# A change to a kernel

A Trainium2 kernel in raw Bass. Each change is traced through the code before it is run; then its result is given, and at the end why.

## The inputs

From the reference program:

~~~python
D_MODEL = 1024
BATCH = 1
SEQ = 256
DEPTH = 1
D_FF = 2816
HEAD_DIM = 64
NSA_HEADS = 8
NSA_KV_GROUPS = 2
NSA_HPG = NSA_HEADS // NSA_KV_GROUPS
CMP_BLOCK = 32
CMP_STRIDE = 16
CMP_HIDDEN = 256
SEL_BLOCK = 64
SEL_TOP_N = 16
SEL_Q_BLOCK = 64
WINDOW = 512
WIN_Q_BLOCK = 128
FOX_HEADS = 8
FOX_Q_BLOCK = 128
MEM_LEN = 256
MEM_HEADS = 4
MEM_HEAD_DIM = D_MODEL // MEM_HEADS
NUM_BUCKETS = 32
MAX_DISTANCE = 128
RMS_EPS = 1e-6
NEG_INF = -1e30
FORCE_BONUS = 1e4
NSA_Q = NSA_HEADS * HEAD_DIM
NSA_KV = NSA_KV_GROUPS * HEAD_DIM
FOX_W = FOX_HEADS * HEAD_DIM
IN_SPLITS = (NSA_Q, NSA_KV, NSA_KV, NSA_KV, NSA_KV, NSA_KV, NSA_KV, 3 * NSA_HEADS,
             FOX_W, FOX_W, FOX_W, FOX_HEADS, D_MODEL, D_MODEL)
IN_WIDTH = NSA_Q + 6 * NSA_KV + 3 * NSA_HEADS + 3 * FOX_W + FOX_HEADS + 2 * D_MODEL
DEPTH_2 = 2
N_A_LAYERS = DEPTH_2 // 2
N_B_LAYERS = DEPTH_2 - N_A_LAYERS
RWKV_HEADS = D_MODEL // HEAD_DIM
GN_EPS = 64e-5
N_Q_HEADS = D_MODEL // HEAD_DIM
N_KV_HEADS = 2
def setup_inputs(seed=0):
    out = dict(first_inputs(seed))
    for name, value in second_inputs(seed + 1).items():
        if name != "x":
            out[name + "_2"] = value
    return out
def setup_inputs(seed=0):
    import zlib
    import numpy as np
    out = dict(_drawn_inputs(seed))
    spreads = {}
    factors = {'ffn1_norm': 4.266,
     'mix_norm': 4.044,
     'cmp_pos_k': 4.257,
     'mem_q_norm': 8.0,
     'mem_kv_norm': 8.0,
     'ffn2_norm': 5.422,
     'ln_mix_2': 2.677,
     'a_w1_2': 8.0,
     'a_w2_2': 8.0,
     'a_gn_g_2': 5.337,
     'a_gn_b_2': 4.672,
     'kv_norm_2': 8.0,
     'k_gain_2': 8.0,
     'b_q_gain_2': 8.0,
     'b_sinks_2': 45.44}
    for name, (base, spread) in spreads.items():
        noise = np.random.default_rng([zlib.crc32(name.encode()), seed]).standard_normal(out[name].shape)
        drawn = base * np.exp(spread * noise) if base else spread * noise
        out[name] = __import__('jax').numpy.asarray(drawn.astype(out[name].dtype))
    for name, factor in factors.items():
        out[name] = (out[name] * factor).astype(out[name].dtype)
    return out
~~~

## The kernel

This version passes the check below. Parts that the changes do not touch are left out, as marked.

~~~python
from contextlib import ExitStack
import numpy as np
import concourse.bass as bass
from concourse import mybir
P = 128
SEQ = 256
TT = SEQ // P
D = 1024
KC = D // P
HD = 64
D_FF = 2816
D_FF2 = 4 * D
# ... lines 13 to 15 left out
CMP_STRIDE, CMP_BLOCK = 16, 32
# ... lines 17 to 20 left out
PAIRS = RH // 2
# ... lines 22 to 46 left out
FIRST = {}
# ... lines 48 to 68 left out
    out, at = {}, 0
# ... lines 70 to 79 left out
    def one(self, n=1):
        self.total += n
        return self.handle, n
    def at(self, k):
        assert self.base + k > 0
        return self.handle, self.base + k
    def mark(self):
        self.marked = self.total
    def since(self, k):
        assert self.marked + k > 0
        return self.handle, self.marked + k
# ... lines 91 to 102 left out
def build(nc, a, out):
    ctx = ExitStack()
    with ctx:
# ... lines 106 to 108 left out
        def sig(name):
            if name not in signals:
                signals[name] = Signal(ctx.enter_context(nc.semaphore(name)))
            return signals[name]
# ... lines 113 to 124 left out
        e.sig, e.sb, e.stage, e.pair, e.over = sig, sb, stage, pair, over
        e.ring = sb(ctx, "ring", [P, RING, TILE])
        e.x = sb(ctx, "x_sb", [P, KC, SEQ])
        e.sq = sb(ctx, "squares", [P, KC, SEQ])
        e.hT = pair(ctx, "hT", [P, KC, SEQ])
        e.spare = tuple(over("spare", part, [P, KC, SEQ]) for part in e.hT)
        e.scale = sb(ctx, "token_scale", [P, SEQ])
# ... lines 132 to 136 left out
        e.small = sb(ctx, "small_sb", [P, SMALL_N])
        e.ps = ctx.enter_context(nc.psum_tensor("ps", [P, 8, 512], F32))
# ... lines 139 to 142 left out
        e.tile_done = Signal(ctx.enter_context(nc.semaphore("tile_done")))
# ... lines 144 to 150 left out
        with ExitStack() as swa:
            kvT = e.pair(swa, "kvT", [P, KC, SEQ])
# ... lines 153 to 156 left out
def small(e, name):
    lo, hi = SMALL_AT[name]
    return e.small[:, lo:hi]
# ... lines 160 to 175 left out
def multiplied(e, eng, g, half=1):
    eng.wait_ge(e.tile_done.handle, 2 * g + half + 1)
# ... lines 178 to 180 left out
    tile, before = CUT[n // 2], n - SPLIT
    return (before < 0 or 2 * CUT[before // 2] + before % 2 < done) and (
        tile - RING not in RAW or 2 * (tile - RING) + 1 < done)
def heads_before(e, act, g):
    heads_after(e, act, 2 * g - 1)
def rests_before(e, dve, g):
    rests_after(e, dve, 2 * g - 1)
def heads_after(e, act, done):
    while may_split(e.hi_issued, done):
        n = e.hi_issued
        tile, before = CUT[n // 2], n - SPLIT
        if n % 2 == 0:
            act.wait_ge(e.loaded[tile % RING].handle, 16 * (tile // RING + 1))
        if before >= 0:
            multiplied(e, act, CUT[before // 2], before % 2)
        act.activation(e.w_hi[:, n % SPLIT, :], e.ring[:, tile % RING, span(n % 2, HALF)],
                       ACT.Copy).then_inc(e.tile_hi.handle, 1)
        e.hi_issued += 1
def rests_after(e, dve, done):
    while may_split(e.lo_issued, done):
        n = e.lo_issued
        dve.wait_ge(e.tile_hi.handle, n + 1)
        dve.tensor_tensor(e.w_lo[:, n % SPLIT, :], e.ring[:, CUT[n // 2] % RING, span(n % 2, HALF)],
                          e.w_hi[:, n % SPLIT, :].bitcast(F32), ALU.subtract).then_inc(e.tile_lo.handle, 1)
        e.lo_issued += 1
def split_before(e, eng, g):
    (heads_before if eng is e.nc.scalar else rests_before)(e, eng, g)
def tile_after(e, eng, g):
    split_before(e, eng, g + 1)
    multiplied(e, eng, g)
def arrived(e, pe, g, half):
    n = 2 * place_in_cut(g) + half
    pe.wait_ge(e.tile_lo.handle, n + 1)
    return e.w_hi[:, n % SPLIT, :], e.w_lo[:, n % SPLIT, :]
def chunks_of(pair):
    return tuple(part.rearrange("p (k n) -> p k n", k=KC) for part in pair)
# ... lines 217 to 222 left out
def product(pe, out, left, right, start, stop):
    pe.matmul(out, left[0], right[0], start=start, stop=False)
    pe.matmul(out, left[0], right[1], start=False, stop=False)
    return pe.matmul(out, left[1], right[0], start=False, stop=stop)
def keep_busy(e, pe, n, bank):
    ident = const(e, "ident")
    for _ in range(n):
        pe.matmul(e.ps[:, bank, 0:P], ident, ident, start=True, stop=True)
def cut(pair, *index):
    return tuple(part[index] for part in pair)
ALL = slice(None)
def span(n, width):
    return slice(n * width, (n + 1) * width)
def col_to_T(e, pe, g, src, bank, arrives=None, between=None):
    for m in range(2):
        w = chunks_of(arrived(e, pe, g, m))
        for k in range(KC):
            if arrives and m == 0:
                arrives(e, pe, k)
            mm = product(pe, e.ps[:, bank, span(m, SEQ)], cut(w, ALL, k, ALL), cut(src, ALL, k, ALL),
                         k == 0, k == KC - 1)
        mm.then_inc(*e.tile_done.one())
        if between and m == 0:
            between()
# ... lines 247 to 255 left out
def row_to_T(e, pe, g, src, k0, first, last):
# ... lines 257 to 259 left out
    if last:
# ... lines 261 to 266 left out
        mm.then_inc(*e.tile_done.one(2))
        return
    for k in range(2):
# ... lines 270 to 272 left out
        mm.then_inc(*e.tile_done.one())
def split_scaled(e, act, dve, factor, dst, tmp, whole=None):
    turned, scaled, headed = e.sig("x_turned"), e.sig("x_scaled"), e.sig("x_hi_ready")
    def place(n):
        t, half = n // 2, n % 2
        return ALL, slice(4 * half, 4 * half + 4), span(t, P)
    if act is not None:
        for n in range(4):
            act.wait_ge(*scaled.at(n + 1))
            act.activation(dst[0][place(n)], tmp[:, n], ACT.Copy).then_inc(*headed.one())
# ... lines 283 to 300 left out
    def vector(self, program):
        program(self.nc.vector)
# ... lines 303 to 312 left out
def two(b):
    return slice(2 * b, 2 * b + 2)
def wait_for_added(e, eng, b):
    eng.wait_ge(*e.sig("residual_added").since(b + 1))
def add_to_residual(e, dve, b, scale, last_tile):
    if b < 3:
        dve.wait_ge(*e.sig("acc_ready").since(b + 1))
    else:
        multiplied(e, dve, last_tile)
    xs = e.x[:, two(b), :].rearrange("p m n -> p (m n)")
    if scale == 1.0:
        x = dve.tensor_tensor(xs, e.ps[:, 4 + b, :], xs, ALU.add)
# ... lines 325 to 365 stand in the diff
    mm.then_inc(*e.sig("sums_done").one())
def scale_inverse(e, dve, bank):
    dve.wait_ge(*e.sig("sums_done").at(1))
    dve.tensor_scalar(e.norm[:, 0, :], e.ps[:, bank, 0:TT], 1.0 / D, RMS_EPS, ALU.mult, ALU.add).then_inc(
# ... lines 370 to 378 left out
        mm = pe.matmul(e.ps[:, bank, span(t, P)], e.norm[:, 2, t:t + 1].to_broadcast([P, P]), const(e, "ident"),
                       start=True, stop=True)
    mm.then_inc(*e.sig("scale_spread").one())
def scale_copy(e, act, bank):
    act.wait_ge(*e.sig("scale_spread").at(1))
    act.activation(e.scale[:, :], e.ps[:, bank, 0:SEQ], ACT.Copy).then_inc(*e.sig("scale_ready").one())
# ... lines 385 to 388 left out
def ffn_stage(e, section, width, gated, scale, outs):
# ... lines 390 to 392 left out
    per = 3 if gated else 2
    g0 = FIRST[section]
    depth = 3
    act_done, whole_ready, hi_ready, hidden_ready, scaled, chain = (
        e.sig(x) for x in ("gate_ready", "hidden_whole_ready", "hidden_hi_ready", "hidden_ready", "gate_scaled", "dve_step"))
    hT = e.hT
    def up_tile(j, which):
        return g0 + (per - 1) * j + max(j - LAG, 0) + which
    def down_tile(j):
        return g0 + (per - 1) * min(j + LAG + 1, steps) + j
    end = down_tile(steps - 1)
    with Open(nc) as block, ExitStack() as stack:
        hid = e.pair(stack, "hidden", [P, depth * 2, SEQ])
        whole = e.sb(stack, f"hidden_whole{nc.next_id()}", [P, 2, 2 * SEQ])
        tmp = e.sb(stack, f"gate{nc.next_id()}", [P, 2, 2 * SEQ])
        def slot(part, j):
            at = 2 * (j % depth)
            return part[:, at:at + 2, :].rearrange("p m n -> p (m n)")
# ... lines 411 to 419 stand in the diff
                pe.wait_ge(*hidden_ready.at(j + 1))
                row_to_T(e, pe, down_tile(j), hid, 2 * (j % depth), j == 0, j == steps - 1)
            for j in range(steps):
# ... lines 423 to 431 stand in the diff
                if j >= LAG:
                    down(j - LAG)
            mark_tail(e)
            for j in range(steps - LAG, steps):
# ... lines 436 to 441 stand in the diff
                if gated:
                    heads_before(e, act, up_tile(j, 0) + 1)
# ... lines 444 to 452 left out
                act.activation(slot(hid[0], j), whole[:, j % 2, :], ACT.Copy).then_inc(*hi_ready.one())
                if j + 1 < steps:
                    heads_before(e, act, up_tile(j + 1, 0))
            heads_after(e, act, 2 * end)
# ... lines 457 to 469 stand in the diff
                if gated:
                    rests_before(e, dve, up_tile(j, 0) + 1)
                    multiplied(e, dve, up_tile(j, 0))
# ... lines 473 to 492 left out
                dve.tensor_tensor(slot(hid[1], j), both, slot(hid[0], j).bitcast(F32),
                                  ALU.subtract).then_inc(*hidden_ready.one())
                if j + 1 < steps:
                    rests_before(e, dve, up_tile(j + 1, 0))
            rests_after(e, dve, 2 * end)
            if section == "ffn1":
                dve.wait_ge(*e.sig("shared_loaded").since(64))
            tail_vector(e, dve, scale, outs, end)
            rests_after(e, dve, 2 * end + 2)
# ... lines 502 to 509 stand in the diff
        scale_spread(self.e, pe, self.bank)
    def scalar(self, act):
        scale_root(self.e, act)
# ... lines 513 to 518 stand in the diff
    g0 = FIRST[section]
    with Open(e.nc) as block:
        @block.sync
        def _(sp):
            feed(e, sp, g0 + 4)
        @block.tensor
        def _(pe):
            mark_tail(e)
            for i in range(4):
                row_to_T(e, pe, g0 + i, src, 2 * i, i == 0, i == 3)
        @block.scalar
        def _(act):
            for i in range(4):
                heads_before(e, act, g0 + i)
# ... lines 533 to 540 stand in the diff
                rests_before(e, dve, g0 + i)
                if beside and i == 1:
                    beside.vector(dve)
            rests_after(e, dve, 2 * (g0 + 3))
            tail_vector(e, dve, 1.0, outs, g0 + 3)
            rests_after(e, dve, 2 * (g0 + 4))
def squares_twice(e, act):
    gained = e.spare[0]
    for n in range(4):
# ... lines 550 to 553 left out
        x.then_inc(*e.sig("squared").one())
def load_stage(e):
# ... lines 556 to 560 left out
    with Open(nc) as block:
        mark_tail(e)
        @block.sync
        def _(sp):
            a = e.a
            lo, hi = SMALL_AT["ffn1_norm"]
            for b in range(4):
                sp.dma_start(e.x[:, two(b), :], a.x[:, two(b), :]).then_inc(*e.x_loaded[b].one(16))
                if b == 0:
                    sp.dma_start(e.small[:, lo:hi], a.small[:, lo:hi]).then_inc(*first.one(16))
            sp.dma_start(e.const[:, 0:P], a.const[:, 0:P]).then_inc(*e.sig("ident_loaded").one(16))
            feed(e, sp, 2 - RING)
            sp.dma_start(e.small[:, hi:], a.small[:, hi:]).then_inc(*rest.one(16))
# ... lines 574 to 578 left out
        def _(pool):
            pool.memset(e.ones[:, :], 1.0).then_inc(*e.sig("ones_made").one())
        @block.scalar
        def _(act):
# ... lines 583 to 594 stand in the diff
            pe.wait_ge(*e.sig("ones_made").at(1))
            pe.wait_ge(*e.sig("ident_loaded").at(16))
            keep_busy(e, pe, 24, 0)
def store_stage(e):
    e.stage()
    stored = e.sig("stored")
    with Open(e.nc) as block:
        @block.sync
        def _(sp):
            for b in range(4):
                wait_for_added(e, sp, b)
                sp.dma_start(e.out[:, two(b), :], e.x[:, two(b), :]).then_inc(*stored.one(16))
            sp.wait_ge(*stored.at(64))
# ... lines 608 to 610 left out
def attention_stage(e, units, fillers=(), hT=None, wide=False):
# ... lines 612 to 620 left out
    with nc.Block() as block, ExitStack() as stack:
# ... lines 622 to 631 left out
            def _(sp):
                feed(e, sp, last_tile + 1)
# ... lines 634 to 673 left out
        def _(act):
            for step in range(n + 2):
                if step < n:
                    act.wait_ge(*max_ready.at(step + 1))
                    st = stat[:, step % 2]
                    for lane in range(4):
                        x = act.activation(lanes(step)[:, lane], lanes(step)[:, lane], ACT.Exp,
                                           bias=st[:, 0, lane:lane + 1], accum_out=st[:, 1, lane:lane + 1])
# ... lines 682 to 684 left out
                if step < len(fillers):
                    g, dst = fillers[step]
# ... lines 687 to 689 left out
                if u >= 0:
# ... lines 691 to 694 left out
                    src = e.ps[:, 4:6, :].rearrange("p b n -> p (b n)")[:, 0:width]
                    act.activation(pT[:, u % 2, 0:width], src, ACT.Copy).then_inc(*copied.one())
        @block.vector
        def _(dve):
            link = Chain(dve, dve_chain)
            for step in range(n + 3):
                if step < n:
# ... lines 702 to 713 left out
                    else:
                        link.done(dve.tensor_reduce(st[:, 0, :], lanes(step), AX, ALU.max))
                        two = lambda v: v.rearrange("p (g c) -> p g c", g=2)
# ... lines 717 to 743 left out
def mixer_section(e):
    nc = e.nc
    with ExitStack() as stack:
        m, memory = Parts(), Parts()
        e.bias = e.sb(stack, "bias", [P, HEADS, SEQ])
# ... lines 749 to 758 left out
        outs = e.sb(stack, "o_parts", [P, 16, SEQ], F32R)
# ... lines 760 to 775 left out
        memory.raw, memory.sq = e.sq, queries
# ... lines 777 to 790 left out
class BiasRow:
# ... lines 792 to 805 left out
    def vector(self, dve, bank):
        dve.wait_ge(*self.table_done.at(1))
        dve.tensor_copy(self.row[:, :], self.e.ps[0:HEADS, bank, :]).then_inc(*self.copied.one())
# ... lines 809 to 811 left out
    def load_back(self, act):
        act.wait_ge(*self.stored.at(16))
        act.dma_start(self.e.bias[:, :, :], bass.AP(self.e.f_dram.tensor, 0, [[1, P], [512, HEADS], [1, SEQ]])).then_inc(
            *self.e.bias_back.one(16))
def mixer_projections(e, m):
    e.stage()
    nc = e.nc
    g = FIRST["mix"]
    evacuated = [e.sig("act_evacuated"), e.sig("dve_evacuated")]
    pairs_ready = e.sig("cmp_pairs_ready")
    scales = RowScale(e, 7)
    s = HD ** -0.5
    natural = {4: m.vsw[:, :, :], 9: m.vf[:, :, 0:256], 10: m.vf[:, :, 256:512]}
    turned = {1: (m.q[:, 0:2, :], s), 2: (m.q[:, 2:4, :], s), 3: (m.ksw[:, :, :], 1.0), 5: (m.qf[:, 0:2, :], s),
              6: (m.qf[:, 2:4, :], s), 7: (m.kf[:, 0:2, :], 1.0), 8: (m.kf[:, 2:4, :], 1.0)}
    N = 11
    with nc.Block() as block, ExitStack() as stack:
        bias = BiasRow(e, stack)
        @block.sync
# ... lines 831 to 848 stand in the diff
                    pe.wait_ge(*evacuated[0 if n - 8 in natural else 1].at({8: 1, 9: 2, 10: 3}[n]))
# ... lines 850 to 864 stand in the diff
                if n in natural:
                    multiplied(e, act, g + n)
                    for t in range(TT):
                        x = act.activation(natural[n][:, t, :], e.ps[:, n % 8, span(t, 256)], ACT.Copy,
                                           scale=e.norm[:, 2, t:t + 1])
# ... lines 870 to 886 stand in the diff
                    dve.scalar_tensor_tensor(out=dst, in0=halves_of(e.ps[:, n % 8, :]), scalar=factor, in1=scale_pairs(e),
                                             op0=ALU.mult, op1=ALU.mult).then_inc(*evacuated[1].one())
def misc_stage(e, m):
# ... lines 890 to 892 left out
        e.sig(x) for x in ("gate_logits_ready", "logits_copied", "forget_logits_ready", "forget_z_ready", "forget_exp_done",
                           "forget_ln_in", "forget_ln_done", "dve_step", "act_step"))
# ... lines 895 to 897 left out
    with nc.Block() as block, ExitStack() as stack:
        @block.sync
        def _(sp):
            feed(e, sp, FIRST["gate_first"] + 1)
# ... lines 902 to 920 left out
        def _(dve):
# ... lines 922 to 932 left out
            dve.tensor_scalar(z, e.ps[0:HEADS, 0, 0:SEQ], small(e, "b_forget")[0:HEADS, :], None,
                              ALU.add).then_inc(*z_ready.one())
            dve.wait_ge(*exp_done.at(1))
            dve.tensor_scalar(work, work, 1.0, None, ALU.add).then_inc(*ln_ready.one())
# ... lines 937 to 943 left out
            end, ahead = CMP_BLOCK - 1, (P - CMP_BLOCK) // CMP_STRIDE + 1
# ... lines 945 to 964 left out
def compress_stage(e, m):
    e.stage()
    nc = e.nc
    g0 = FIRST["cmp"]
# ... lines 969 to 975 left out
    with nc.Block() as block, ExitStack() as stack:
# ... lines 977 to 983 left out
        def _(sp):
            feed(e, sp, g0 + 4 + FILLERS)
# ... lines 986 to 1059 left out
        def _(dve):
            link = Chain(dve, chain)
            for kind in range(2):
                pos = small(e, "pos_k" if kind == 0 else "pos_v")
                for half in range(2):
                    src = m.pairs_kv[kind][:, :, 16 * half:16 * half + 240].rearrange("p g (c s) -> p s g c", s=16)[:, 0:16:2]
# ... lines 1066 to 1117 left out
def nsa_unit(e, m, t, i):
# ... lines 1119 to 1130 left out
    def values(pe, pT, out):
        lasts = []
        for g in range(GROUPS):
            dst = out[g * HD:(g + 1) * HD, 0:P]
# ... lines 1135 to 1151 left out
    keys, _ = keys_of(t)
# ... lines 1153 to 1178 left out
def up_stage(e, m, memory):
    e.stage()
    nc = e.nc
    g0 = FIRST["up"]
# ... lines 1183 to 1185 left out
    with nc.Block() as block, ExitStack() as stack:
# ... lines 1187 to 1189 left out
        def _(sp):
            sp.dma_start(memory.raw[:, :, :], e.a.mem).then_inc(*memory.loaded.one(16))
            feed(e, sp, g0 + 4)
        @block.gpsimd
        def _(pool):
            for n in range(4):
                for half in range(2):
                    at = 8 * half + 2 * n
                    pool.tensor_tensor(m.ab[:, at:at + 2, :], m.ab[:, at:at + 2, :], scale_pairs(e),
                                       ALU.mult).then_inc(*gate_scaled.one())
        @block.scalar
        def _(act):
            heads_before(e, act, g0 + 1)
            for n in range(4):
                for half in range(2):
                    v = flat(m.ab[:, 8 * half + 2 * n:8 * half + 2 * n + 2, :])
                    act.wait_ge(*gate_scaled.at(2 * n + half + 1))
                    act.activation(v, v, ACT.Sigmoid).then_inc(*sig_done.one())
            for n in range(4):
                heads_before(e, act, g0 + n + 1)
                act.wait_ge(*y_done.at(n + 1))
                act.activation(flat(m.y[0][:, 2 * n:2 * n + 2, :]), y[:, n % 2, :], ACT.Copy).then_inc(*headed.one())
        @block.tensor
        def _(pe):
            for n in range(4):
                if n >= 2:
                    pe.wait_ge(*y_done.at(n - 1))
                for mt in range(2):
                    w = chunks_of(arrived(e, pe, g0 + n, mt))
                    for which, src in enumerate((m.o_nsa, m.o_fox)):
                        for k in range(4):
                            mm = product(pe, e.ps[:, 2 * (n % 2) + which, span(mt, SEQ)],
                                         cut(w, ALL, 4 * which + k, ALL), cut(src, ALL, k, ALL), k == 0, k == 3)
                    mm.then_inc(*e.tile_done.one())
        @block.vector
        def _(dve):
# ... lines 1226 to 1230 left out
            for n in range(4):
# ... lines 1232 to 1238 left out
                dve.tensor_tensor(y[:, n % 2, :], y[:, n % 2, :], part[:, n % 2, :], ALU.add).then_inc(*y_done.one())
            rest(3)
class MemoryInput:
    def __init__(self, e, memory):
        self.e, self.memory = e, memory
        self.headed, self.squared, self.ready = (e.sig(x) for x in ("mem_hi_ready", "mem_squared", "mem_ready"))
        for signal in (self.squared, self.ready):
            signal.mark()
    def scalar(self, act):
        act.wait_ge(self.memory.loaded.handle, 16)
        for b in range(4):
            for k in (2 * b, 2 * b + 1):
                x = act.activation(self.memory.T[0][:, k, :], self.memory.raw[:, k, :], ACT.Copy,
                                   scale=small(self.e, "mem_kv_norm")[:, k:k + 1])
            x.then_inc(*self.headed.one())
        for b in range(4):
            act.activation(self.memory.sq[:, two(b), :], self.memory.raw[:, two(b), :], ACT.Square).then_inc(*self.squared.one())
    def vector(self, dve):
        for b in range(4):
            dve.wait_ge(*self.headed.at(b + 1))
            for k in (2 * b, 2 * b + 1):
                x = dve.scalar_tensor_tensor(out=self.memory.T[1][:, k, :], in0=self.memory.raw[:, k, :],
                                             scalar=small(self.e, "mem_kv_norm")[:, k:k + 1],
                                             in1=self.memory.T[0][:, k, :].bitcast(F32), op0=ALU.mult, op1=ALU.subtract)
        x.then_inc(*self.ready.one())
def memory_projections(e, memory):
    squared, ready = (e.sig(x) for x in ("mem_squared", "mem_ready"))
# ... lines 1266 to 1268 left out
    sums, mean, root, inverse, spread, spread_copied = (
        e.sig(x) for x in ("mem_sums_done", "mem_mean_ready", "mem_root_ready", "mem_inverse_ready", "mem_scale_spread",
                           "mem_scale_ready"))
    g = FIRST["memk"]
    flat = lambda v: v.rearrange("p m n -> p (m n)")
    query_scale = e.sig("query_scale_ready")
    with nc.Block() as block:
# ... lines 1276 to 1284 stand in the diff
                pe.wait_ge(*squared.since(4))
                wait_for_added(e, pe, 3)
                for t in range(TT):
                    for k in range(KC):
                        mm = pe.matmul(e.ps[:, 7, t:t + 1], memory.sq[:, k, span(t, P)], e.ones[:, 0:1],
                                       start=(k == 0), stop=(k == KC - 1))
                mm.then_inc(*sums.one())
            pe.wait_ge(*ready.since(1))
            for n in range(12):
                if n == 0:
# ... lines 1295 to 1299 left out
                    mm.then_inc(*spread.one())
# ... lines 1301 to 1315 left out
        def _(act):
            act.wait_ge(*mean.at(1))
            act.activation(e.norm[:, 4, :], e.norm[:, 0, :], ACT.Sqrt).then_inc(*root.one())
            act.wait_ge(*spread.at(1))
            act.activation(memory.scale[:, :], e.ps[:, 7, 0:SEQ], ACT.Copy).then_inc(*spread_copied.one())
            for n in range(12):
                heads_before(e, act, g + n + 1)
                if 4 <= n < 8:
                    multiplied(e, act, g + n)
                    for t in range(TT):
                        x = act.activation(memory.vm[:, t, span(n - 4, 256)], e.ps[:, n, span(t, 256)], ACT.Copy,
                                           scale=e.norm[:, 5, t:t + 1])
# ... lines 1328 to 1330 left out
                if n >= 8:
                    multiplied(e, act, g + n)
# ... lines 1333 to 1338 stand in the diff
            dve.reciprocal(e.norm[:, 5, :], e.norm[:, 4, :]).then_inc(*inverse.one())
            for n in range(12):
                rests_before(e, dve, g + n + 1)
# ... lines 1342 to 1393 left out
        w.before, w.cum, w.ep = big(stack, "before", "cum", "ep")
# ... lines 1395 to 1406 left out
def rwkv_norm_tensor(e, w, pe):
    gained = e.spare[0]
    sums, spread = e.sig("sums_done"), e.sig("scale_spread")
# ... lines 1410 to 1412 left out
        for which, src in enumerate((e.sq, gained)):
# ... lines 1414 to 1419 left out
    for which in range(2):
# ... lines 1421 to 1450 left out
def rwkv_projections(e, w):
# ... lines 1452 to 1454 left out
        e.sig(x) for x in ("token_shift_ready", "xs_ready", "x_hi_ready", "mixed_ready", "act_evacuated",
                           "lora_in_done", "lora_hidden_ready", "lora_out_done", "lora_out_copied", "load0"))
# ... lines 1457 to 1461 left out
    with nc.Block() as block:
        @block.sync
        def _(sp):
            sp.dma_start(w.g2_tail[:, :], e.a.g2_tail).then_inc(*tail_loaded.one(16))
            feed(e, sp, g_lora + 2)
# ... lines 1467 to 1505 left out
        def _(pe):
# ... lines 1507 to 1546 left out
            for mt in range(KC):
                dst = e.ps[:, mt // 2, (mt % 2) * SEQ:(mt % 2 + 1) * SEQ]
# ... lines 1549 to 1604 left out
    before, cum, ep, em = w.before, w.cum, w.ep, w.em
    AR2 = w.AR[:, :, :, :, :].rearrange("p m c w n -> p (m c w n)")
    sq = AR2[:, 0:2048].rearrange("p (m n) -> p m n", m=KC)
# ... lines 1608 to 1611 left out
    mid, end, late = (w.zscale[:, n] for n in range(3))
# ... lines 1613 to 1660 left out
        def _(pool):
            pool.memset(all2(before), 1.0).then_inc(*ones.one())
            pool.wait_ge(*ones.at(1))
            pool.memset(chunked_(before)[:, :, 0:1], 0.0).then_inc(*restarts.one())
        @block.scalar
        def _(act):
            act.activation(all2(w.ldT), all2(w.ldT), ACT.Copy, scale=-float(np.exp(-0.5))).then_inc(*logs.one())
            act.wait_ge(*kk_ready.at(1))
            act.activation(sq, w.bT[:, :, :], ACT.Square).then_inc(*squared.one())
            act.wait_ge(*sums_done.at(1))
            act.activation(inv[:, 0, :], e.ps[0:RH, 0, 0:SEQ], ACT.Sqrt).then_inc(*root.one())
            act.wait_ge(*cum_ready.at(1))
            act.activation(all2(ep), all2(cum), ACT.Exp).then_inc(*exps.one())
            act.activation(all2(em), all2(cum), ACT.Exp, scale=-1.0).then_inc(*exps.one())
            act.wait_ge(*scale_in.at(1))
            act.activation(w.zscale[:, 3, :, 0], late[:, :, 0], ACT.Exp)
            act.wait_ge(*prev_ready.at(1))
            act.activation(all2(before), all2(before), ACT.Exp).then_inc(*exps.one())
# ... lines 1679 to 1730 left out
        def _(pool):
            pool.memset(v.full.rearrange("p s n -> p (s n)"), 0.0)
            pool.memset(v.turned[0:BLK, :, BLK:2 * BLK], 0.0).then_inc(*cleared.one())
# ... lines 1734 to 1886 left out
    half = base
    while half < BLK:
        for at in range(0, BLK, 2 * half):
# ... lines 1890 to 1901 left out
def rwkv_halves(e, w):
# ... lines 1903 to 1908 left out
        e.sig(x) for x in ("gram_k_done", "gram_kept", "rhs_done", "rhs_copied", "u_done", "u_copied", "y_done", "y_copied",
                           "state_done", "state_ready", "load0", "dve_step"))
# ... lines 1911 to 1922 left out
    with nc.Block() as block, ExitStack() as stack:
# ... lines 1924 to 1926 left out
        def _(sp):
            lo, hi = ROWS_AT["gn_g"][0], ROWS_AT["gn_b"][1]
            sp.dma_start(flat(w.cum), e.a.rows[:, lo:hi]).then_inc(*loaded.one(16))
            sp.wait_ge(*loaded.at(16))
        @block.gpsimd
        def _(pool):
            for par in range(2):
                x = pool.memset(Z[par * HD:(par + 1) * HD, :, span(1 - par, HD)], 0.0)
            x.then_inc(*empty.one())
# ... lines 1936 to 2007 left out
        def _(act):
            copy = lambda dst, src: act.activation(dst, src, ACT.Copy)
            for n in range(1, N + 3):
# ... lines 2011 to 2020 left out
                if 0 <= n - 3:
                    t, pair = place(n - 3)
                    if not t:
                        act.wait_ge(*z_done.at(n - 2))
                        for par in range(2):
                            ch = slice(par * HD, (par + 1) * HD)
                            x = act.activation(Z[ch, pair, span(par, HD)], e.ps[ch, 7, span(par, HD)], ACT.Copy,
                                               scale=w.zscale[ch, 3, pair, 0:1])
# ... lines 2029 to 2049 left out
def rwkv_group_norm(e, w, dst):
    e.stage()
    (centred, squared, var_ready, root, y_ready, turned, chain) = (
        e.sig(x) for x in ("y_centred", "squares_summed", "mean_ready", "root_ready", "x_normed", "x_turned", "dve_step"))
# ... lines 2054 to 2057 left out
    gain = flat(w.cum)[:, 0:D]
    with e.nc.Block() as block, ExitStack() as stack:
# ... lines 2060 to 2064 left out
        def _(dve):
# ... lines 2066 to 2069 left out
            dve.tensor_tensor(y, y, over(1), ALU.subtract).then_inc(*centred.one())
            dve.wait_ge(*squared.at(1))
            link.done(dve.tensor_reduce(st[:, 2, :], heads(w.em), AX, ALU.add))
            dve.tensor_scalar(st[:, 2, :], st[:, 2, :], 1.0 / HD, GN_EPS, ALU.mult, ALU.add).then_inc(*var_ready.one())
# ... lines 2074 to 2076 left out
            for t in range(TT):
                link.done(dve.tensor_tensor(tokens(w.before)[:, t], tokens(w.before)[:, t], gain, ALU.mult))
                dve.tensor_tensor(tokens(w.before)[:, t], tokens(w.before)[:, t], tokens(w.ep)[:, t], ALU.add).then_inc(*y_ready.one())
            split_scaled(e, None, dve, gate, dst, tmp)
        @block.scalar
        def _(act):
            act.wait_ge(*centred.at(1))
            act.activation(flat(w.em), flat(w.before), ACT.Square).then_inc(*squared.one())
            act.wait_ge(*var_ready.at(1))
            act.activation(st[:, 3, :], st[:, 2, :], ACT.Sqrt).then_inc(*root.one())
            split_scaled(e, act, None, gate, dst, tmp)
        @block.tensor
        def _(pe):
            keep_busy(e, pe, 12, 0)
            for n in range(4):
                t, half = n // 2, n % 2
                pe.wait_ge(*y_ready.at(t + 1))
                for k in range(4):
                    tr = pe.transpose(e.ps[:, n, k * P:(k + 1) * P],
                                      tokens(w.before)[:, t, (4 * half + k) * P:(4 * half + k + 1) * P], const(e, "ident"))
                tr.then_inc(*turned.one())
def heads_of_v(w):
    return w.v[:, :, :].rearrange("p t (h d) -> p (t h) d", d=HD)
def swa_section(e, kvT):
    with ExitStack() as stack:
# ... lines 2102 to 2106 left out
        swa_projections(e, s, kvT)
        attention_stage(e, [swa_unit(e, s, t, j) for t in range(TT) for j in range(4)])
        out_stage(e, "wo2", s.o, [("ln_mlp1", e.hT)])
def swa_projections(e, s, kvT):
    e.stage()
    g_kv, g_q = FIRST["kv"], FIRST["wq"]
    (raw, squared, sums_done, mean_done, root, inv_ready, spread, sinks_loaded, chain) = (
        e.sig(x) for x in ("qk_copied", "qk_squared", "qk_sums_done", "qk_mean_ready", "qk_root_ready", "qk_inverse_ready",
                           "qk_inverse_spread", "load0", "dve_step"))
    head_sum = const(e, "head_sum").rearrange("p (m n) -> p m n", m=PAIRS)
    head_back = const(e, "head_back").rearrange("p (m n) -> p m n", m=PAIRS)
    flat = lambda v: v.rearrange("p m n -> p (m n)")
    with e.nc.Block() as block, ExitStack() as stack:
        sq = e.sb(stack, "qk_squares", [P, PAIRS + 1, SEQ])
# ... lines 2121 to 2129 stand in the diff
            multiplied(e, sp, g_kv - 1)
            sp.dma_start(s.sinks[:, :], e.a.rows[:, slice(*ROWS_AT["sinks"])]).then_inc(*sinks_loaded.one(16))
            feed(e, sp, g_q + 4)
# ... lines 2133 to 2153 stand in the diff
                if pair % 2 == 0:
                    pe.wait_ge(*squared.at(pair // 2 + 2))
                mm = pe.matmul(e.ps[0:RH, 6, 0:SEQ], head_sum[:, pair, :], sq[:, pair, :], start=(pair == 0), stop=(pair == PAIRS - 1))
# ... lines 2157 to 2160 left out
            for n in range(PAIRS + 1):
                which = 1 if n == PAIRS else 0
                mm = pe.matmul(e.ps[:, n // 2, n % 2 * SEQ:(n % 2 + 1) * SEQ], head_back[0:RH, n % PAIRS, :],
                               inv[:, 2, which, :], start=True, stop=True)
                if n % 2 or n == PAIRS:
# ... lines 2166 to 2173 stand in the diff
                x = act.activation(s.v[:, t, :], e.ps[:, 5, span(t, P)], ACT.Copy, scale=e.norm[:, 2, t:t + 1])
            x.then_inc(*raw.one())
            for n in range(4):
                tile_after(e, act, g_q + n)
                act.activation(flat(s.q[:, 2 * n:2 * n + 2, :]), e.ps[:, 1 + n, :], ACT.Copy).then_inc(*raw.one())
                act.activation(flat(sq[:, 2 * n:2 * n + 2, :]), e.ps[:, 1 + n, :], ACT.Square).then_inc(*squared.one())
            act.wait_ge(*mean_done.at(1))
            act.activation(inv[:, 1], inv[:, 0], ACT.Sqrt).then_inc(*root.one())
# ... lines 2182 to 2188 stand in the diff
            dve.wait_ge(*sums_done.at(1))
            for which in range(2):
                x = dve.scalar_tensor_tensor(out=inv[:, 0, which, :], in0=e.ps[0:RH, 6 + which, 0:SEQ], scalar=1.0 / HD,
                                             in1=square[:, :], op0=ALU.mult, op1=ALU.mult)
            link.done(x)
            dve.tensor_scalar(inv[:, 0], inv[:, 0], RMS_EPS, None, ALU.add).then_inc(*mean_done.one())
# ... lines 2195 to 2200 left out
            for b in range(5):
                dve.wait_ge(*spread.at(b + 1))
# ... lines 2203 to 2236 left out
    for at in range(0, len(columns), 256):
        yield w[:, columns[at:at + 256]].reshape(KC, P, 2, P).transpose(1, 2, 0, 3).reshape(P, TILE)
def row_tiles(w):
    for at in range(0, w.shape[0], 256):
# ... lines 2241 to 2248 left out
    half = n_heads // 2
# ... lines 2250 to 2263 left out
    at, start = {}, 0
# ... lines 2265 to 2267 left out
        at[name] = np.arange(start, start + width)
# ... lines 2269 to 2274 left out
        for half in range(2):
# ... lines 2276 to 2298 left out
def lay_out_small(i, misc):
    two = lambda v: np.concatenate([v, v])[:, None]
# ... lines 2301 to 2323 left out
        for half in range(2):
# ... lines 2325 to 2362 left out
    a.x, a.mem, a.stream, a.small, a.const = (aps[n] for n in ("x", "mem", "stream", "small", "const"))
# ... lines 2364 to 2368 left out
~~~

## The check

Each version is built for the chip and then run in the instruction-level simulator with its race detector on. The run must end, and the outputs must be finite and agree with the reference within bounds. A version can fail by a data race, a semaphore race, a deadlock, NaN or inf, wrong values, a read of memory that it has not written, or a refusal by the build. The simulator fills memory that was never written with NaN and refuses most reads of bytes that still belong to an earlier tile.

## Change 1, to the kernel above

~~~diff
--- before.py
+++ after.py
@@ -325,41 +325,62 @@
     else:
         x = dve.scalar_tensor_tensor(out=xs, in0=e.ps[:, 4 + b, :], scalar=scale, in1=xs, op0=ALU.mult, op1=ALU.add)
     x.then_inc(*e.sig("residual_added").one())
-def rest_of_gained(e, dve, b, outs):
-    dve.wait_ge(*e.sig("x_hi_ready").since(b + 1))
-    for gain, dst in outs:
-        for k in (2 * b, 2 * b + 1):
-            x = dve.scalar_tensor_tensor(out=dst[1][:, k, :], in0=e.x[:, k, :], scalar=small(e, gain)[:, k:k + 1],
-                                         in1=dst[0][:, k, :].bitcast(F32), op0=ALU.mult, op1=ALU.subtract)
+def rest_of_gained(e, dve, b, out):
+    gain, dst = out
+    for k in (2 * b, 2 * b + 1):
+        x = dve.scalar_tensor_tensor(out=dst[1][:, k, :], in0=e.x[:, k, :], scalar=small(e, gain)[:, k:k + 1],
+                                     in1=dst[0][:, k, :].bitcast(F32), op0=ALU.mult, op1=ALU.subtract)
     x.then_inc(*e.sig("x_ready").one())
 def tail_vector(e, dve, scale, outs, last_tile):
     for n in range(6 if outs else 4):
         if n < 4:
             add_to_residual(e, dve, n, scale, last_tile)
         if outs and n >= 2:
-            rest_of_gained(e, dve, n - 2, outs)
-def tail_scalar(e, act, outs, wait=wait_for_added):
-    for n in range(5):
-        if n < 4:
-            wait(e, act, n)
-            for gain, dst in outs:
-                for k in (2 * n, 2 * n + 1):
-                    x = act.activation(dst[0][:, k, :], e.x[:, k, :], ACT.Copy, scale=small(e, gain)[:, k:k + 1])
-            x.then_inc(*e.sig("x_hi_ready").one())
-        if n >= 1:
-            act.activation(e.sq[:, two(n - 1), :], e.x[:, two(n - 1), :], ACT.Square).then_inc(*e.sig("squared").one())
-def x_arrives(e, pe, k):
+            dve.wait_ge(*e.sig("x_hi_ready").since(n - 1))
+            rest_of_gained(e, dve, n - 2, outs[0])
+    for i, later in enumerate(outs[1:] if outs else ()):
+        for n in range(4):
+            dve.wait_ge(*e.sig("x_hi_ready").since(4 * i + n + 5))
+            rest_of_gained(e, dve, n, later)
+def head_of_gained(e, act, b, out):
+    gain, dst = out
+    for k in (2 * b, 2 * b + 1):
+        x = act.activation(dst[0][:, k, :], e.x[:, k, :], ACT.Copy, scale=small(e, gain)[:, k:k + 1])
+    x.then_inc(*e.sig("x_hi_ready").one())
+def square_of_x(e, act, b):
+    act.activation(e.sq[:, two(b), :], e.x[:, two(b), :], ACT.Square).then_inc(*e.sig("squared").one())
+def tail_scalar(e, act, outs, wait=wait_for_added, then=None):
+    for n in range(4):
+        wait(e, act, n)
+        head_of_gained(e, act, n, outs[0])
+        if n >= 2:
+            square_of_x(e, act, n - 2)
+    for later in outs[1:]:
+        for n in range(4):
+            head_of_gained(e, act, n, later)
+    if then:
+        then()
+    square_of_x(e, act, 2)
+    square_of_x(e, act, 3)
+def x_arrives(e, pe, k, out=0):
     if k % 2 == 0:
-        pe.wait_ge(*e.sig("x_ready").since(k // 2 + 1))
-def scale_squares(e, pool):
+        pe.wait_ge(*e.sig("x_ready").since(4 * out + k // 2 + 1))
+def first_to_T(e, pe, g, src, bank):
+    w = [chunks_of(arrived(e, pe, g, m)) for m in range(2)]
+    for k in range(KC):
+        x_arrives(e, pe, k)
+        for m in range(2):
+            mm = product(pe, e.ps[:, bank, span(m, SEQ)], cut(w[m], ALL, k, ALL), cut(src, ALL, k, ALL),
+                         k == 0 and m == 0, k == KC - 1 and m == 1)
+    mm.then_inc(*e.tile_done.one(2))
+def sum_squares(e, dve):
     summed = e.sig("squares_summed")
-    for b in range(1, 4):
-        pool.wait_ge(*e.sig("squared").since(b + 1))
-        if b > 1:
-            pool.wait_ge(*summed.at(b - 1))
-        pool.tensor_tensor(e.sq[:, two(0), :], e.sq[:, two(0), :], e.sq[:, two(b), :], ALU.add).then_inc(*summed.one())
+    dve.wait_ge(*e.sig("squared").since(4))
+    dve.tensor_tensor(e.sq[:, 0:4, :], e.sq[:, 0:4, :], e.sq[:, 4:8, :], ALU.add).then_inc(*summed.one())
+    dve.wait_ge(*summed.at(1))
+    dve.tensor_tensor(e.sq[:, two(0), :], e.sq[:, two(0), :], e.sq[:, two(1), :], ALU.add).then_inc(*summed.one())
 def scale_sums(e, pe, bank):
-    pe.wait_ge(*e.sig("squares_summed").at(3))
+    pe.wait_ge(*e.sig("squares_summed").at(2))
     for t in range(TT):
         for k in range(2):
             mm = pe.matmul(e.ps[:, bank, t:t + 1], e.sq[:, k, span(t, P)], e.ones[:, 0:1], start=(k == 0), stop=(k == 1))
@@ -411,9 +432,6 @@
         @block.sync
         def _(sp):
             feed(e, sp, g0 + per * steps)
-        @block.gpsimd
-        def _(pool):
-            scale_squares(e, pool)
         @block.tensor
         def _(pe):
             def down(j):
@@ -423,9 +441,11 @@
                 if j >= 2:
                     pe.wait_ge(*hidden_ready.at(j - 1))
                 for which in range(per - 1):
-                    if j == 0 and which == 0:
-                        col_to_T(e, pe, up_tile(j, which), hT, 2 * (j % 2) + which, arrives=x_arrives,
-                                 between=lambda: scale_sums(e, pe, 7))
+                    nth = (per - 1) * j + which
+                    if nth == 0:
+                        first_to_T(e, pe, up_tile(j, which), hT, 2 * (j % 2) + which)
+                    elif nth == 1:
+                        col_to_T(e, pe, up_tile(j, which), hT, 2 * (j % 2) + which, between=lambda: scale_sums(e, pe, 7))
                         scale_spread(e, pe, 7)
                     else:
                         col_to_T(e, pe, up_tile(j, which), hT, 2 * (j % 2) + which)
@@ -436,6 +456,7 @@
                 down(j)
         @block.scalar
         def _(act):
+            heads_after(e, act, 2 * (g0 + 1))
             scale_root(e, act)
             scale_copy(e, act, 7)
             for j in range(steps):
@@ -457,13 +478,15 @@
             if section == "ffn1":
                 act.wait_ge(*e.sig("shared_loaded").since(64))
             if outs:
-                tail_scalar(e, act, outs)
+                tail_scalar(e, act, outs, then=lambda: heads_after(e, act, 2 * end + 2))
             elif outs is not None:
                 squares_twice(e, act)
             heads_after(e, act, 2 * end + 2)
         @block.vector
         def _(dve):
             link = Chain(dve, chain)
+            sum_squares(e, dve)
+            rests_after(e, dve, 2 * (g0 + 1))
             scale_inverse(e, dve, 7)
             for j in range(steps):
                 both = whole[:, j % 2, :]
@@ -502,8 +525,6 @@
 class RowScale:
     def __init__(self, e, bank):
         self.e, self.bank = e, bank
-    def pool(self, pool):
-        scale_squares(self.e, pool)
     def sums(self, pe):
         scale_sums(self.e, pe, self.bank)
     def spread(self, pe):
@@ -513,6 +534,7 @@
         scale_copy(self.e, act, self.bank)
     def vector(self, dve):
         scale_inverse(self.e, dve, self.bank)
+    def spread_ready(self, dve):
         dve.wait_ge(*self.e.sig("scale_ready").at(1))
 def out_stage(e, section, src, outs, beside=None):
     e.stage()
@@ -533,8 +555,7 @@
                 if beside and i == 1:
                     beside.scalar(act)
             heads_after(e, act, 2 * (g0 + 3))
-            tail_scalar(e, act, outs)
-            heads_after(e, act, 2 * (g0 + 4))
+            tail_scalar(e, act, outs, then=lambda: heads_after(e, act, 2 * (g0 + 4)))
         @block.vector
         def _(dve):
             for i in range(4):
@@ -583,12 +604,12 @@
             act.wait_ge(*first.at(16))
             def arrived_x(e, act, b):
                 act.wait_ge(*e.x_loaded[b].at(16))
-            tail_scalar(e, act, [("ffn1_norm", e.hT)], arrived_x)
-            heads_after(e, act, 0)
+            tail_scalar(e, act, [("ffn1_norm", e.hT)], arrived_x, then=lambda: heads_after(e, act, 0))
         @block.vector
         def _(dve):
             for b in range(4):
-                rest_of_gained(e, dve, b, [("ffn1_norm", e.hT)])
+                dve.wait_ge(*e.sig("x_hi_ready").since(b + 1))
+                rest_of_gained(e, dve, b, ("ffn1_norm", e.hT))
             rests_after(e, dve, 0)
         @block.tensor
         def _(pe):
@@ -831,18 +852,19 @@
         def _(sp):
             bias.sync(sp)
             feed(e, sp, g + N)
-        @block.gpsimd
-        def _(pool):
-            scales.pool(pool)
         @block.tensor
         def _(pe):
             for n in range(N):
                 if n == 0:
-                    col_to_T(e, pe, g, e.hT, 0, arrives=x_arrives, between=lambda: scales.sums(pe))
+                    first_to_T(e, pe, g, e.hT, 0)
+                    continue
+                if n == 1:
+                    col_to_T(e, pe, g + 1, e.hT, 1, between=lambda: scales.sums(pe))
                     scales.spread(pe)
+                    continue
+                if n == 3:
                     pe.wait_ge(*e.sig("scale_ready").at(1))
                     bias.tensor(pe, 7)
-                    continue
                 if n == 7:
                     pe.wait_ge(*bias.copied.at(1))
                 if n >= 8:
@@ -850,15 +872,16 @@
                 (col_to_natural if n in natural else col_to_T)(e, pe, g + n, e.hT, n % 8)
         @block.scalar
         def _(act):
+            heads_after(e, act, 2 * (g + 1))
             scales.scalar(act)
-            heads_before(e, act, g + 1)
+            heads_before(e, act, g + 2)
             act.wait_ge(*pairs_ready.at(1))
             for kind in range(2):
                 for group in range(GROUPS):
                     act.activation(m.pairs_kv[kind][HD:P, group, 0:SEQ - 1], m.pairs_kv[kind][0:HD, group, 1:SEQ], ACT.Copy)
             for n in range(1, N):
                 heads_before(e, act, g + n + 1)
-                if n == 3:
+                if n == 4:
                     bias.store(act)
                 if n == 6:
                     bias.load_back(act)
@@ -870,17 +893,22 @@
                     x.then_inc(*evacuated[0].one())
         @block.vector
         def _(dve):
+            sum_squares(e, dve)
+            rests_after(e, dve, 2 * (g + 1))
             scales.vector(dve)
-            tile_after(e, dve, g)
+            rests_before(e, dve, g + 2)
+            scales.spread_ready(dve)
+            multiplied(e, dve, g)
             for kind in range(2):
                 for group in range(GROUPS):
                     x = dve.tensor_tensor(m.pairs_kv[kind][0:HD, group, :],
                                           e.ps[group * HD:(group + 1) * HD, 0, span(kind, SEQ)],
                                           e.scale[group * HD:(group + 1) * HD, :], ALU.mult)
             x.then_inc(*pairs_ready.one())
-            bias.vector(dve, 7)
             for n in range(1, N):
                 rests_before(e, dve, g + n + 1)
+                if n == 3:
+                    bias.vector(dve, 7)
                 if n in turned:
                     multiplied(e, dve, g + n)
                     dst, factor = turned[n]
@@ -1276,9 +1304,6 @@
         @block.sync
         def _(sp):
             feed(e, sp, g + 12)
-        @block.gpsimd
-        def _(pool):
-            scale_squares(e, pool)
         @block.tensor
         def _(pe):
             def mem_sums():
@@ -1333,6 +1358,8 @@
                     act.activation(flat(memory.qm[:, two(n - 8), :]), e.ps[:, n - 8, :], ACT.Copy)
         @block.vector
         def _(dve):
+            rests_before(e, dve, g + 1)
+            sum_squares(e, dve)
             dve.wait_ge(*sums.at(1))
             dve.tensor_scalar(e.norm[:, 0, :], e.ps[:, 7, 0:TT], 1.0 / D, RMS_EPS, ALU.mult, ALU.add).then_inc(*mean.one())
             dve.wait_ge(*root.at(1))
@@ -2121,9 +2148,6 @@
         inv = e.sb(stack, "qk_inverse", [RH, 3, 2, SEQ])
         square = e.sb(stack, "scale_squared", [RH, SEQ])
         scales = RowScale(e, 7)
-        @block.gpsimd
-        def _(pool):
-            scales.pool(pool)
         @block.sync
         def _(sp):
             feed(e, sp, g_kv)
@@ -2133,21 +2157,20 @@
             sp.wait_ge(*sinks_loaded.at(16))
         @block.tensor
         def _(pe):
-            w = chunks_of(arrived(e, pe, g_kv, 0))
+            w = [chunks_of(arrived(e, pe, g_kv, half)) for half in range(2)]
             for k in range(KC):
                 x_arrives(e, pe, k)
-                mm = product(pe, e.ps[:, 0, 0:SEQ], cut(w, ALL, k, ALL), cut(kvT, ALL, k, ALL), k == 0, k == KC - 1)
-            mm.then_inc(*e.tile_done.one())
-            scales.sums(pe)
-            w = chunks_of(arrived(e, pe, g_kv, 1))
-            for t in range(TT):
-                for k in range(KC):
-                    mm = product(pe, e.ps[:, 5, span(t, P)], cut(kvT, ALL, k, span(t, P)), cut(w, ALL, k, ALL),
-                                 k == 0, k == KC - 1)
-            mm.then_inc(*e.tile_done.one())
-            scales.spread(pe)
+                product(pe, e.ps[:, 0, 0:SEQ], cut(w[0], ALL, k, ALL), cut(kvT, ALL, k, ALL), k == 0, k == KC - 1)
+                for t in range(TT):
+                    mm = product(pe, e.ps[:, 5, span(t, P)], cut(kvT, ALL, k, span(t, P)), cut(w[1], ALL, k, ALL),
+                                 k == 0 and t == 0, k == KC - 1 and t == 1)
+            mm.then_inc(*e.tile_done.one(2))
+            for k in range(KC):
+                x_arrives(e, pe, k, 1)
             for n in range(4):
-                col_to_T(e, pe, g_q + n, e.hT, 1 + n)
+                col_to_T(e, pe, g_q + n, e.hT, 1 + n, between=(lambda: scales.sums(pe)) if n == 0 else None)
+                if n == 0:
+                    scales.spread(pe)
             pe.wait_ge(*squared.at(1))
             pe.matmul(e.ps[0:RH, 7, 0:SEQ], head_sum[:, 0, :], sq[:, PAIRS, :], start=True, stop=True)
             for pair in range(PAIRS):
@@ -2166,8 +2189,8 @@
                     mm.then_inc(*spread.one())
         @block.scalar
         def _(act):
+            heads_after(e, act, 2 * (g_kv + 1))
             scales.scalar(act)
-            tile_after(e, act, g_kv)
             act.activation(s.q[:, PAIRS, :], e.ps[:, 0, 0:SEQ], ACT.Copy).then_inc(*raw.one())
             act.activation(sq[:, PAIRS, :], e.ps[:, 0, 0:SEQ], ACT.Square).then_inc(*squared.one())
             for t in range(TT):
@@ -2182,7 +2205,11 @@
         @block.vector
         def _(dve):
             link = Chain(dve, chain)
+            sum_squares(e, dve)
+            rests_after(e, dve, 2 * (g_kv + 1))
             scales.vector(dve)
+            rests_before(e, dve, g_kv + 2)
+            scales.spread_ready(dve)
             link.done(dve.tensor_tensor(square[:, :], e.scale[0:RH, :], e.scale[0:RH, :], ALU.mult))
             for n in range(5):
                 rests_before(e, dve, g_kv + n + 1)
~~~

### Trace

1. Hunks in order.
- Tail helpers: `rest_of_gained`, `tail_vector` and `tail_scalar` go one output at a time. `squared` for blocks 2 and 3 moves behind `then()`. `first_to_T` is new and keeps both halves open in one bank. `sum_squares` on the vector queue replaces the Pool's `scale_squares`, and `squares_summed` now reaches 2.
- `ffn_stage`: Pool block removed, sums moved to the second up tile, early `heads_after`/`rests_after(2 * (g0 + 1))`.
- `RowScale`: `pool` removed, `spread_ready` split off.
- `out_stage`, `load_stage`: `then` carries `heads_after`.
- `mixer_projections`: first tile through `first_to_T`, sums in tile 1, bias table moved to n == 3.
- `memory_projections`: Pool block removed; the vector queue starts with `rests_before(e, dve, g + 1)` and `sum_squares`.
- `swa_projections`: both kv halves interleaved over banks 0 and 5, sums in tile g_q, `tile_after(e, act, g_kv)` removed.

2. `first_to_T`: does m = 1 overwrite correctly with no start of its own? The first matmul (k = 0, m = 0) has start True and clears the written-bits of the whole 2 KiB bank, as the Trainium skill's PSUM page states. The m = 1 columns then have clear bits, so their first matmul overwrites and later ones add. Columns 0:256 and 256:512 are disjoint. `one(2)` gives the same tile total of two. Bank 5 in the swa stage, started at t == 0 only, works the same way. Closed.

3. `sum_squares`: `squared.since(4)` is met by four `square_of_x` calls, in order 0, 1, 2, 3. The first add makes e.sq[:, 0:4], increments, and `summed.at(1)` orders the second add, which ends at 2. `scale_sums` waits `.at(2)` and reads chunks 0 and 1. The operands are SBUF f32 on one partition range. Closed by `pe.wait_ge(*e.sig("squares_summed").at(2))`.

4. Tail counts. With two outs, `x_hi_ready` runs 1..4 for out 0 and 5..8 for out 1. The vector queue waits n - 1 for n = 2..5, so 1..4, then `4 * i + n + 5`, so 5..8 at i = 0. `x_ready` likewise reaches 8, and `x_arrives(..., 1)` waits 5..8. The swa stage needs kvT as out 0; the line giving that list is left out.

5. The ffn start. ACT issues heads for done = 2(g0+1), i.e. those freed by tile g0. The vector queue sums the squares and issues the same rests, then `scale_inverse` waits for sums. PE runs tile g0 from operands split in the preceding stage, then half 0 of the next tile, then `scale_sums`. No wait here depends on a later instruction of the same cycle. Bank 7 gets the sums and the spread before any `down` writes it, since `down(0)` waits `hidden_ready`, which follows the scale. Closed.

6. The mixer start. ACT does heads(2(g+1)), `scales.scalar`, `heads_before(g + 2)`, then waits `pairs_ready`. The vector queue does `sum_squares`, rests(2(g+1)), `scale_inverse`, `rests_before(g + 2)`, then `spread_ready`. The rests for g+2 need ACT heads, and ACT reaches those after `scale_copy`, which needs only the inverse already given by the vector queue. ACT waits `pairs_ready` only after those heads. At n == 3 PE waits `scale_ready` before the bias table on bank 7, and the vector queue copies it out at its own n == 3. ACT's `bias.store` comes at n == 4. Closed.

7. The swa stage. ACT reads bank 0 without `tile_after(e, act, g_kv)`. `scale_copy` has waited `scale_spread`, incremented by a PE matmul issued after tile g_kv; the TensorE page of the Trainium skill states that matmuls complete in program order. Bank 5 is now written after `x_ready` 1; on the vector queue the adds reading banks 4, 5 and 6 precede that increment, and that queue is FIFO. Its `rests_before(g_kv + 2)` needs heads that ACT issues in `tile_after(g_q)`, and the ACT lines printed between do not wait on the vector queue's later work. Closed on what is printed.

8. `memory_projections`. Is the new first vector call satisfiable? It is `rests_before(e, dve, g + 1)`, i.e. `rests_after(e, dve, 2g + 1)`. For each n that may split it does `dve.wait_ge(e.tile_hi.handle, n + 1)`.
- The preceding `out_stage` ended with `heads_after(e, act, 2 * (g0 + 4))` and `rests_after(e, dve, 2 * (g0 + 4))`. The stage waits `wait_for_added(e, pe, 3)` and on MemoryInput's signals, which come from that out stage, so g0 + 4 = g and both counters stand where done = 2g left them.
- `may_split` requires `2 * CUT[before // 2] + before % 2 < done`. For the next n, `before` is half 0 of tile g, whose index is 2g. 2g < 2g is false, so neither queue issued it. 2g < 2g + 1 is true, so the vector queue now enters the loop.
- The RAW clause concerns tile - RING, a tile the ring has already passed, so it does not stop this n; tiles remain in the stream (12 here and those of later stages).
- So the vector queue waits for `tile_hi` to reach n + 1, with that head not yet issued.

9. Who issues that head? Only ACT, in `heads_after`. ACT's program in this stage is printed from its first line: `act.wait_ge(*mean.at(1))`, the Sqrt, `act.wait_ge(*spread.at(1))`, the scale copy, and only then the loop with `heads_before(e, act, g + n + 1)`. At n = 0 that call would issue the head, with the same bound 2g + 1.
- `mean` is incremented by `dve.tensor_scalar(e.norm[:, 0, :], ...).then_inc(*mean.one())`, which now stands after `rests_before(e, dve, g + 1)` and `sum_squares`.
- Before the change the vector queue waited `sums.at(1)`, gave `mean`, and reached its first `rests_before` in the loop. The Pool did the summing independently.

10. Can PE break the cycle? PE may finish half 0 of tile g and increment `tile_done`, but the vector queue waits on `tile_hi`, which only ACT's split increments. ACT waits on `mean`, which no PE instruction gives. The cycle is: vector waits `tile_hi`; ACT waits `mean`; `mean` comes from a later vector instruction. It holds on every schedule.

11. Weighing. The accumulation, tail counts, ffn, mixer and swa places close on the printed lines, apart from the unseen order of the two outs. The memory projections stage holds a certain cycle between the vector and scalar queues, and comes before the swa stage. The forecast is a hang in that stage.

Verdict before the run: it deadlocks (chance of passing: 7 in 100).

### Result

The version deadlocked.

~~~text
DeadlockException: Deadlock detected!
simulate(): machine quiescent with 50 timeline(s) still parked — deadlock:
  core 0 I-150: parked on SemWait { wait: SyncWait { sync_type: semaphore, id: 106, ant_name: Some("tile_lo_ready"), wait_mode: sem_ge_imm, wait_value: Some(6), wait_reg: None }, receive_overhead_ns: 0 }
  core 0 I-1899: parked on SemWait { wait: SyncWait { sync_type: semaphore, id: 131, ant_name: Some("mean_ready"), wait_mode: sem_ge_imm, wait_value: Some(1), wait_reg: None }, receive_overhead_ns: 8 }
  core 0 I-2124: parked on SemWait { wait: SyncWait { sync_type: semaphore, id: 118, ant_name: Some("squared"), wait_mode: sem_ge_imm, wait_value: Some(8), wait_reg: None }, receive_overhead_ns: 7 }
[cut]
~~~

## Trying a fix

The message, which is cut, shows I-2124 waiting for `squared` 8 and I-1899 waiting for `mean_ready` 1; I-150's `tile_lo_ready` 6 likely belongs to a queue behind the missing rests. In `load_stage`, `mark_tail(e)` precedes four increments, so `squared` stands at 4. In `ffn_stage` the tensor function calls `mark_tail(e)` before the vector function is built. `sum_squares`, moved there from the Pool block built earlier, therefore asks for 4 + 4 = 8. Only this stage's tail gives 5 to 8, behind `scale_root`, which waits for `mean_ready`, which follows `sum_squares`. The wait must be taken before the new mark; the tail still needs the mark where it stands. Steps 8 to 10's separate cycle in `memory_projections` also needs its early `rests_before` removed; the loop repeats that call.

~~~diff
--- before.py
+++ after.py
@@ -374,7 +374,7 @@
                          k == 0 and m == 0, k == KC - 1 and m == 1)
     mm.then_inc(*e.tile_done.one(2))
-def sum_squares(e, dve):
+def sum_squares(e, dve, all_squared=None):
     summed = e.sig("squares_summed")
-    dve.wait_ge(*e.sig("squared").since(4))
+    dve.wait_ge(*(all_squared or e.sig("squared").since(4)))
     dve.tensor_tensor(e.sq[:, 0:4, :], e.sq[:, 0:4, :], e.sq[:, 4:8, :], ALU.add).then_inc(*summed.one())
     dve.wait_ge(*summed.at(1))
@@ -418,4 +418,5 @@
         e.sig(x) for x in ("gate_ready", "hidden_whole_ready", "hidden_hi_ready", "hidden_ready", "gate_scaled", "dve_step"))
     hT = e.hT
+    all_squared = e.sig("squared").since(4)
     def up_tile(j, which):
         return g0 + (per - 1) * j + max(j - LAG, 0) + which
@@ -486,5 +487,5 @@
         def _(dve):
             link = Chain(dve, chain)
-            sum_squares(e, dve)
+            sum_squares(e, dve, all_squared)
             rests_after(e, dve, 2 * (g0 + 1))
             scale_inverse(e, dve, 7)
@@ -1359,5 +1360,4 @@
         @block.vector
         def _(dve):
-            rests_before(e, dve, g + 1)
             sum_squares(e, dve)
             dve.wait_ge(*sums.at(1))
~~~

The first ffn stage now waits for `squared` 4, which the load stage gives, and later ffn stages use the preceding tail's mark. The mixer, memory and swa projections show no mark before their call, so their default count holds. In the memory stage the vector queue reaches `mean` without a new head. The remaining risk is a fault hidden by this early deadlock, in the swa order of outputs or in left-out waits; the printed lines make a pass likelier than not. Chance of passing: 77 in 100.

The patched version passed the check.

The run confirms that, with both edits in, the version passes; the patched version was not run on a chip. Taking `all_squared` before the mark cures the fault. The hunk in `memory_projections` is not proven, since no run tested it alone; it gives up the vector queue's early rests ahead of `sum_squares` there. The owner of I-150 was a guess at left-out lines. No other printed caller of `sum_squares` shows a mark traced ahead of it in its stage, but the default still reads the mark at the call.

## Why change 1 failed

`since(k)` returns `self.marked + k` when the line is traced, so its value depends on the emission order of the engine blocks, not on when an engine reaches the wait. Before change 1 the Pool block, traced ahead of the tensor block, evaluated its `since(b + 1)` on the old mark. The rule comes from the code and the message; the body of `mark_tail` is left out. A chip would hang too: the emitted waits form a cycle.

The trace in hindsight. The forecast was right, but by a wrong cause: steps 8 to 10 decided it in `memory_projections`, while the run stopped earlier, in the first ffn stage.

Step 3: "`squared.since(4)` is met by four `square_of_x` calls" is false in `ffn_stage`, where the wait asks for four counts more than those calls give: 8 in the first ffn stage. Step 5: "No wait here depends on a later instruction of the same cycle" is false; that wait needs the squares of ACT's own tail. Step 11: "The forecast is a hang in that stage" is false, and so is its statement that the ffn place closes on the printed lines.

The cycle of steps 8 to 10 was never reached by a run. The patched version drops that `rests_before` call, so its pass does not show whether the cycle was real. Steps 8 and 9 rest partly on left-out values of CUT, RING and SPLIT. Step 4 leaves the order of the outs unseen.

To carry over. When a wait built from a trace-time mark moves in the order of tracing, work out its count at its new place: a mark call that is now traced ahead of it shifts its value to the next round, whichever engine's block holds either.
